# A change to a kernel

A Trainium2 kernel in Tile. Each change is traced through the code before it is run; then its result is given, and at the end why.

## The inputs

From the reference program:

~~~python
D_MODEL = 1024
BATCH = 1
SEQ = 1024
DEPTH = 2
GRID_W = 64
CTX_LEN = 256
N_EVEN = (DEPTH + 1) // 2
N_ODD = DEPTH // 2
EPS = 1e-6
ROPE_THETA = 10000.0
Q_BLOCK = 128
MOD_STD = 0.5
D_RNN = D_MODEL // 2
LRU_BLOCKS = 8
LRU_BS = D_RNN // LRU_BLOCKS
LRU_CONV_W = 4
LRU_PAD = (1, 2)
RG_C = 8.0
LRU_A_MIN = 0.9
LRU_A_MAX = 0.999
MLA_HEADS = 8
MLA_NOPE = 64
MLA_ROPE = 32
MLA_V = (D_MODEL - D_RNN) // MLA_HEADS
MLA_Q_RANK = 3 * D_MODEL // 8
MLA_KV_RANK = D_MODEL // 4
IN_AB = 2 * D_RNN + MLA_Q_RANK + MLA_KV_RANK + MLA_ROPE
DIFF_HEADS = 8
DIFF_DH = D_MODEL // (2 * DIFF_HEADS)
IN_C = 3 * D_MODEL
D_FF = 2816
FFN_CONV_W = 3
FFN_PAD = (1, 1)
kernel_name = 'hybrid_rglru_mla_diffattn_convffn_dit'
~~~

The reference program's inputs, by name, type and shape:

~~~text
x: float32 [1, 1024, 1024]
c: float32 [1, 1024]
ctx: float32 [1, 256, 1024]
c_ctx: float32 [1024]
w_mod: float32 [2, 1024, 6144]
b_mod: float32 [2, 6144]
g_norm1: float32 [2, 1024]
g_norm2: float32 [2, 1024]
w_in_ab: float32 [1, 1024, 1696]
lru_conv_w: float32 [1, 4, 512]
lru_conv_b: float32 [1, 512]
lru_gate_w: float32 [1, 2, 2, 8, 64, 64]
lru_gate_b: float32 [1, 2, 2, 512]
lru_lambda: float32 [1, 2, 512]
mla_g_q: float32 [1, 384]
mla_g_kv: float32 [1, 256]
mla_w_uq: float32 [1, 384, 768]
mla_w_ukv: float32 [1, 256, 1024]
mla_gq_nope: float32 [1, 64]
mla_gk_nope: float32 [1, 64]
mla_gq_rope: float32 [1, 32]
mla_gk_rope: float32 [1, 32]
w_out_ab: float32 [1, 1024, 1024]
w_in_c: float32 [1, 1024, 3072]
diff_gq: float32 [1, 64]
diff_gk: float32 [1, 64]
diff_lam: float32 [1, 4, 64]
diff_g_out: float32 [1, 128]
w_out_c: float32 [1, 1024, 1024]
ffn_w_up: float32 [2, 1024, 5632]
ffn_conv_w: float32 [2, 3, 2816]
ffn_conv_b: float32 [2, 2816]
ffn_w_down: float32 [2, 2816, 1024]
~~~

## The kernel

This version passes the check below. Parts that the changes do not touch are left out, as marked.

~~~python
import math
from contextlib import ExitStack
import numpy as np
import concourse.bass as bass
import concourse.bacc as bacc
import concourse.tile as tile
from concourse import mybir
from concourse.masks import make_identity
from concourse.bass_utils import run_bass_kernel_spmd
F32 = mybir.dt.float32
F32R = mybir.dt.float32r
AF = mybir.ActivationFunctionType
ALU = mybir.AluOpType
AX = mybir.AxisListType
MUL, ADD, SUB = ALU.mult, ALU.add, ALU.subtract
P = 128
D = 1024
KT = D // P
SEQ, CTX = 1024, 256
NTX, NTC = SEQ // P, CTX // P
NT = NTX + NTC
TOK = SEQ + CTX
EPS = 1e-6
DFF = 2816
NF = DFF // P
# ... lines 26 to 30 left out
FRONT0 = "n n n n q n q n q n q n q n q n q n q n q q q"
FRONT1 = """i0 r0 i0 r0 r0 r0 r0 i1 r1 r0 i1 r1 r1 r1 r1 i2 r2 r1 i2 r2 r2 r2 r2 i3 r3 r2 i3 r3 r3 r3 r3
k k k k k k k k k k k r3"""
MODS = dict(f0="", f1="", f2="", f3="", e="p4 p5 p6 p7 p8 p9")
LAM_INIT = 0.8 - 0.6 * math.exp(-0.3)
COLS = {}
# ... lines 37 to 44 left out
NCOL = _n
class K:
    def __init__(self, tc, io):
        self.tc, self.nc, self.io = tc, tc.nc, io
    def sb(self, stack, name, **kw):
        return stack.enter_context(self.tc.tile_pool(name=name, bufs=1, reuse_waits="tile", **kw))
    def ps(self, stack, name):
        return self.sb(stack, name, space=bass.MemoryType.PSUM)
    def round_to(self, eng, out, x):
        nc = self.nc
        if eng == "p":
            nc.gpsimd.tensor_scalar(out, x, 1.0, 1.0, op0=MUL, op1=MUL)
        elif eng == "a":
            nc.scalar.copy(out, x)
        else:
            nc.vector.tensor_copy(out, x)
    def rest(self, eng, out, x, hi):
        e = self.nc.gpsimd if eng == "p" else self.nc.vector
        e.tensor_tensor(out, x, hi.bitcast(F32), op=SUB)
    def unit(self, src, pool=None, bufs=4, heng="p", leng="v"):
        n = src.shape[-1]
        size = 1024 if pool is None else n
        raw = self.W.tile([P, 1024], F32, tag="wr", bufs=3, name="wr")
        self.nc.sync.dma_start(raw[:, :n], src)
        pool = pool or self.W
        hi = pool.tile([P, size], F32R, tag="wh", bufs=bufs, name="wh")
        lo = pool.tile([P, size], F32R, tag="wl", bufs=bufs, name="wl")
        self.round_to(heng, hi[:, :n], raw[:, :n])
        self.rest(leng, lo[:, :n], raw[:, :n], hi[:, :n])
        return hi, lo
    def mm3(self, out, a, b, start, stop):
        mm = self.nc.tensor.matmul
        mm(out, a[0], b[0], start=start, stop=False)
        mm(out, a[1], b[0], start=False, stop=False)
        mm(out, a[0], b[1], start=False, stop=stop)
    def rstd(self, pool, ms, n, p=P, eng="p"):
        nc = self.nc
        y = pool.tile([P, 24], F32, tag="rs_y", bufs=4, name="rs_y")[:p, :n]
        t = pool.tile([P, 24], F32, tag="rs_t", bufs=4, name="rs_t")[:p, :n]
# ... lines 84 to 93 left out
    def col(self, name, i=0, n=1):
        o, w = COLS[name]
        assert i + n <= w
        return self.cols[:, o + i:o + i + n]
    def mod_chunk_pe(self, pool, l, ch):
        nc, io = self.nc, self.io
        ps = self.PS.tile([P, 2, 512], F32, tag="p2", bufs=4, name="modps")
        raws = dict(tag="wr", bufs=3, name="wr") if pool is self.W else dict(tag="mr", bufs=6, name="mr")
        brow = pool.tile([P, 1024], F32, **raws)[0:1, :512]
        nc.sync.dma_start(brow, io["b_mod"][l:l + 1, ch * 512:(ch + 1) * 512])
        for u in range(4):
            raw = pool.tile([P, 1024], F32, **raws)
# ... lines 106 to 110 left out
        rows = self.S.tile([2, 512], F32, tag="mrow", bufs=1, name="mrow")
# ... lines 112 to 121 left out
    def mod_chunk_dve(self, pool, l, ch, nctx):
        nc, io = self.nc, self.io
        if pool is self.W:
            both = pool.tile([P, 1024], F32, tag="wh", bufs=4, name="macc")
            acc = [both[:, c * 512:(c + 1) * 512] for c in range(2)]
        else:
            acc = [pool.tile([P, 512], F32, tag=f"macc{c}", bufs=1, name="macc") for c in range(nctx)]
# ... lines 129 to 131 left out
        for u in range(4):
            raw = self.W.tile([P, 1024], F32, tag="wr", bufs=3, name="wr")
# ... lines 134 to 139 left out
        ps = self.PS.tile([P, 2, 512], F32, tag="p2", bufs=4, name="modps")
        for c in range(nctx):
            if which in (2, 5):
                nc.tensor.matmul(ps[0:1, c, :], self.ones[:, 0:1], acc[c], start=True, stop=True)
                rows = self.S.tile([2, 512], F32, tag="mrow", bufs=1, name="mrow")
                nc.vector.tensor_copy(rows[0:1, :], ps[0:1, c, :])
                nc.sync.dma_start(self.garow[l, which // 3, c][:, (ch % 2) * 512:(ch % 2 + 1) * 512], rows[0:1, :])
            else:
# ... lines 148 to 150 left out
                nc.vector.tensor_copy(self.mcol[l][:, 4 * ch:4 * ch + 4, c], ps[:, c, 0:4])
    def run(self, work, order):
        for x in order.split():
            if x in work:
                next(work[x], None)
            else:
                self.mods0(x)
    def mods0(self, place):
        for x in MODS[place].split():
            if x[0] == "p":
                self.mod_chunk_pe(self.W, 0, int(x[1:]))
            else:
                self.mod_chunk_dve(self.W, 0, int(x[1:]), 2)
    def mod_finish(self, l, half, c):
        a = self.C.tile([P, 8], F32, tag=f"A{l}{half}{c}", name="A")
        b = self.C.tile([P, 8], F32, tag=f"B{l}{half}{c}", name="B")
        o = 24 * half
        self.nc.vector.scalar_tensor_tensor(a, self.mcol[l][:, o + 8:o + 16, c], 1.0,
                                            self.col("g1" if half == 0 else "g2", 8 * l, 8), op0=ADD, op1=MUL)
        self.nc.vector.tensor_copy(b, self.mcol[l][:, o:o + 8, c])
        return a, b
    def ga(self, pool, l, half, c, tag):
        t = pool.tile([P, D], F32, tag=tag, name="ga")
        self.nc.sync.dma_start(t, self.garow[l, half, c].to_broadcast([P, D]))
        return t
    def normV(self, pool, xt, AB, v, n=P, out=None):
        nc = self.nc
        A, B = AB
        xn = xt if out is None else out
        ps = self.PS.tile([P, 2, 512], F32, tag="p2", bufs=4, name="ntp")
        psv = ps.rearrange("p a (b c) -> p (a b) c", c=P)
        ss = pool.tile([P, 1], F32, tag="ss", bufs=4, name="ss")
# ... lines 183 to 193 left out
    def normT(self, pool, xt, AB, uh, ul, c0):
        v = pool.tile([P, KT, P], F32, tag="v", bufs=2, name="v")
        self.normV(pool, xt, AB, v)
        self.split(v, uh[:, :, c0:c0 + P], ul[:, :, c0:c0 + P])
    def split(self, x, hi, lo):
        self.nc.scalar.copy(hi, x)
        self.rest("v", lo, x, hi)
    def lru_prep(self):
        nc, S = self.nc, self.S
        lam = self.col("lam", 0, 8)
        def t(nm):
            return S.tile([P, 8], F32, tag="lp_" + nm, name=nm)
        ng, e, z, z2, s = t("ng"), t("e"), t("z"), t("z2"), t("s")
        nc.vector.tensor_scalar(ng, lam, -1.0, None, op0=MUL)
        nc.vector.tensor_tensor(e, lam, ng, op=ALU.min)
        nc.scalar.activation(e, e, AF.Exp)
        nc.vector.tensor_scalar(z, e, 2.0, None, op0=ADD)
        nc.vector.reciprocal(z, z)
        nc.vector.tensor_mul(z, z, e)
        nc.vector.tensor_mul(z2, z, z)
        n = 21
        nc.vector.memset(s, 1.0 / n)
        for k in range(n - 2, 0, -2):
            nc.vector.tensor_mul(s, s, z2)
            nc.vector.tensor_scalar(s, s, 1.0 / k, None, op0=ADD)
        nc.vector.tensor_mul(s, s, z)
        nc.vector.tensor_scalar(ng, ng, 0.0, None, op0=ALU.max)
        nc.vector.scalar_tensor_tensor(s, s, 2.0, ng, op0=MUL, op1=ADD)
        self.sp8 = self.C.tile([P, 8], F32, tag="sp8", name="sp8")
        self.sp4 = self.C.tile([P, 8], F32, tag="sp4", name="sp4")
        nc.vector.tensor_scalar(self.sp8, s, -8.0, None, op0=MUL)
        nc.vector.tensor_scalar(self.sp4, s, 4.0, None, op0=MUL)
    def lru(self, L, f, xg):
        nc = self.nc
        xr, gel = xg[f]
        xc = L.tile([P, TOK], F32, tag="xc", name="xc")
        nc.vector.tensor_scalar(xc, xr, self.col("lcw", 4 * f + 1), self.col("lcb", f), op0=MUL, op1=ADD)
        for tap, sh in ((0, -1), (2, 1), (3, 2)):
            for s, e in ((0, SEQ), (SEQ, TOK)):
                o0, o1 = (s - sh, e) if sh < 0 else (s, e - sh)
                nc.vector.scalar_tensor_tensor(xc[:, o0:o1], xr[:, o0 + sh:o1 + sh], self.col("lcw", 4 * f + tap),
                                               xc[:, o0:o1], op0=MUL, op1=ADD)
        xh = L.tile([P, TOK], F32R, tag="xh", name="xh")
        xl = L.tile([P, TOK], F32R, tag="xl", name="xl")
        self.round_to("p", xh, xc)
        self.rest("v", xl, xc, xh)
        gh, gl = self.unit(self.io["gate_w"][f], pool=L, bufs=1)
        G = {}
        for d in range(2):
            for g in range(2):
                out = G[d, g] = L.tile([P, TOK], F32, tag=f"gate{d}{g}", name="gate")
                gs = slice((2 * d + g) * P, (2 * d + g + 1) * P)
                w = (gh[:, gs], gl[:, gs])
                yield
                pa = self.PS.tile([P, 2, 512], F32, tag="p2", bufs=4, name="gpa")
                if g == 0:
                    pb = self.PS.tile([P, 2, 512], F32, tag="p2", bufs=4, name="gpb")
                for o, c0, n in ((pa[:, 0, :], 0, 512), (pa[:, 1, :], 512, 512), (pb[:, g, :256], 1024, 256)):
                    self.mm3(o, w, (xh[:, c0:c0 + n], xl[:, c0:c0 + n]), True, True)
                b = self.col("lgb", (2 * d + g) * 4 + f)
                nc.scalar.activation(out[:, 0:SEQ], pa.rearrange("p a b -> p (a b)"), AF.Sigmoid, bias=b)
                nc.scalar.activation(out[:, SEQ:TOK], pb[:, g, :256], AF.Sigmoid, bias=b)
            nc.gpsimd.tensor_tensor(out, out, xc, op=MUL)
        T = [L.tile([P, TOK], F32, tag=f"h{d}", name="t") for d in range(2)]
        for d in range(2):
            nc.scalar.activation(T[d], G[d, 0], AF.Tanh, scale=self.sp4[:, 4 * d + f:4 * d + f + 1])
        for d in range(2):
            nc.scalar.activation(G[d, 0], G[d, 0], AF.Exp, scale=self.sp8[:, 4 * d + f:4 * d + f + 1])
        for d in range(2):
            nc.scalar.activation(T[d], T[d], AF.Sqrt)
        yield
        for d in range(2):
            a, i, h = G[d, 0], G[d, 1], T[d]
            nc.vector.scalar_tensor_tensor(h, a, 1.0, h, op0=ADD, op1=MUL)
            nc.vector.tensor_mul(i, i, h)
            if d == 0:
                nc.vector.tensor_tensor_scan(h[:, SEQ:], a[:, SEQ:], i[:, SEQ:], 0.0, MUL, ADD)
                nc.vector.tensor_tensor_scan(h[:, :SEQ], a[:, :SEQ], i[:, :SEQ], h[:, TOK - 1:TOK], MUL, ADD)
            else:
                def rv(t, s, e):
                    return t[:, s:e][:, ::-1]
                nc.vector.tensor_tensor_scan(rv(h, SEQ, TOK), rv(a, SEQ, TOK), rv(i, SEQ, TOK), 0.0, MUL, ADD)
                nc.vector.tensor_tensor_scan(rv(h, 0, SEQ), rv(a, 0, SEQ), rv(i, 0, SEQ), h[:, SEQ:SEQ + 1], MUL, ADD)
        nc.vector.tensor_add(T[0], T[0], T[1])
        nc.vector.tensor_mul(T[0], T[0], gel)
        nc.sync.dma_start(self.y_d[f], T[0])
    def rope(self, pool, src, Ct, St, dst, H, half, eng):
        nc = self.nc
        w = 4 * half
        A = pool.tile([P, H, w], F32, tag="ropeA", bufs=2, name="ropeA")
        B = pool.tile([P, H, w], F32, tag="ropeB", bufs=2, name="ropeB")
        bc = [P, H, w]
        eng.tensor_tensor(A, src, Ct.unsqueeze(1).to_broadcast(bc), op=MUL)
        eng.tensor_tensor(B, src, St.unsqueeze(1).to_broadcast(bc), op=MUL)
        def halves(t, x):
            return t[:, :, x * 2 * half:(x + 1) * 2 * half].rearrange("p h (y n) -> p h y n", y=2)
        for x in range(2):
            eng.tensor_tensor(halves(dst, x), halves(A, x), halves(B, x)[:, :, ::-1, :], op=ADD)
    def evacT(self, hi, lo, ps, scale):
        nc = self.nc
        if scale is None:
            nc.scalar.copy(hi, ps)
            self.rest("v", lo, ps, hi)
        else:
            nc.scalar.activation(hi, ps, AF.Copy, scale=scale)
            nc.vector.scalar_tensor_tensor(lo, ps, scale, hi.bitcast(F32), op0=MUL, op1=SUB)
    def layer0_front(self):
        nc, io, tc = self.nc, self.io, self.tc
        with ExitStack() as st:
            with ExitStack() as st1:
                U = self.sb(st1, "u0")
                u = [[U.tile([P, KT, n], F32R, tag=f"u{x}{i}", name="u") for x in range(2)]
                     for i, n in enumerate((512, 512, 256))]
                def ut(t):
                    i, j = divmod(t, 4)
                    return [x[:, :, j * P:(j + 1) * P] for x in u[i]]
                with ExitStack() as st2:
                    F = self.sb(st2, "front0")
                    for ch in (2, 3, 0, 1):
                        self.mod_chunk_pe(F, 0, ch)
                    AB = [self.mod_finish(0, 0, c) for c in range(2)]
                    xs, vs = {}, {}
                    def load(t):
                        xs[t] = F.tile([P, D], F32, tag="x", bufs=4, name="x")
                        nc.scalar.dma_start(xs[t], self.h0(t))
                    def norm(t):
                        vs[t] = F.tile([P, KT, P], F32, tag="v", bufs=2, name="v")
                        self.normV(F, xs[t], AB[t >= NTX], vs[t])
                    norms = self.staggering(range(NT), (load, 0), (norm, 1), (lambda t: self.split(vs[t], *ut(t)), 2))
                    latents = self.latents(self.sb(st, "latents", side="right"), ut)
                    work = {"n": norms, "q": latents(0), "k": latents(1)}
                    self.run(work, FRONT0)
                self.lru_prep()
                L = self.sb(st, "lru", side="right")
                def proj(f):
                    w = self.unit(io["w_in_fm"][f])
                    pa = self.PS.tile([P, 2, 512], F32, tag="p2", bufs=4, name="xpa")
                    pb = self.PS.tile([P, 2, 512], F32, tag="p2", bufs=4, name="xpb")
                    for i, o in enumerate((pa[:, 0, :], pa[:, 1, :], pb[:, 0, :256])):
                        for k in range(KT):
                            self.mm3(o, [x[:, k * P:(k + 1) * P] for x in w],
                                     [x[:, k, :] for x in u[i]], k == 0, k == KT - 1)
                    return pa.rearrange("p a b -> p (a b)"), pb[:, 0, :256]
                xg = {}
                def inputs(f):
                    pa, pb = proj(f)
                    gel = L.tile([P, TOK], F32, tag="gel", bufs=2, name="gel")
                    xr = L.tile([P, TOK], F32, tag="xr", bufs=1, name="xr")
                    nc.scalar.copy(xr[:, :SEQ], pa)
                    nc.scalar.copy(xr[:, SEQ:], pb)
                    xg[f] = (xr, gel)
                    yield
                    pa, pb = proj(4 + f)
                    nc.scalar.activation(gel[:, :SEQ], pa, AF.Gelu_apprx_tanh)
                    nc.scalar.activation(gel[:, SEQ:], pb, AF.Gelu_apprx_tanh)
                for f in range(4):
                    work[f"i{f}"], work[f"r{f}"] = inputs(f), self.lru(L, f, xg)
                with tc.manual_schedule(engines={mybir.EngineType.Activation}):
                    self.run(work, FRONT1)
            self.mla_up()
            self.mods0("e")
    def latents(self, L, ut):
        nc, io = self.nc, self.io
        weights, pss = {}, {}
        parts = (("w_in_q", 384, 2, "gq", 0, 3), ("w_in_kv", 288, 3, "gkv", 3, 2))
        def product(item):
            j, t = item
            _, n, per, _, _, _ = parts[j]
            ps = pss[item] = self.PS.tile([P, 2, 512], F32, tag="p2", bufs=4, name="latp")
            for k in range(KT):
                o = (k % per) * n
                self.mm3(ps[:, 0, :n], [x[:, k, :] for x in ut(t)], [x[:, o:o + n] for x in weights[k // per]],
                         k == 0, k == KT - 1)
        def finish(item):
            j, t = item
            _, n, _, gain, k0, nk = parts[j]
            ps = pss.pop(item)
            xn = L.tile([P, 384], F32, tag="lxn", bufs=2, name="xn")
            ss = L.tile([P, 2], F32, tag="lss", bufs=4, name="ss")
            segs = [(0, nk * P)] + ([(nk * P, 32)] if j else [])
            for i, (c, w) in enumerate(segs):
                nc.scalar.activation(xn[:, c:c + w], ps[:, 0, c:c + w], AF.Square, scale=w ** -0.5,
                                     accum_out=ss[:, i:i + 1])
            m = len(segs)
            nc.vector.tensor_scalar(ss[:, :m], ss[:, :m], EPS, None, op0=ADD)
            r = self.rstd(L, ss[:, :m], m)
            for i, (c, w) in enumerate(segs):
                nc.vector.tensor_scalar(xn[:, c:c + w], ps[:, 0, c:c + w], r[:, i:i + 1], None, op0=MUL)
            if j:
                nc.sync.dma_start(self.kr_d[t], xn[:, nk * P:nk * P + 32])
            o = L.tile([P, 2, 3, P], F32R, tag="lo", bufs=2, name="o")
            for k in range(nk):
                nc.tensor.transpose(ps[:, 1, k * P:(k + 1) * P], xn[:, k * P:(k + 1) * P], self.ident)
            for k in range(nk):
                self.evacT(o[:, 0, k, :], o[:, 1, k, :], ps[:, 1, k * P:(k + 1) * P], self.col(gain, k))
            nc.sync.dma_start(self.latT_d[t][:, :, k0:k0 + nk, :], o[:, :, :nk, :].bitcast(F32))
        def weigh(item):
            j, t = item
            wname, n, per, _, _, _ = parts[j]
            for w in range((KT + per - 1) // per if t == 0 else 0):
                weights[w] = self.unit(io[wname][w][:, :min(per, KT - w * per) * n])
        return lambda j: self.staggering([(j, t) for t in range(NT)], (weigh, 0), (product, 0), (finish, 1))
    def mla_up(self):
        nc, io = self.nc, self.io
        with ExitStack() as st:
            M = self.sb(st, "mla")
            uq = [self.unit(io["w_uq"][k]) for k in range(3)]
            ukv = [self.unit(io["w_ukv"][k], pool=M, bufs=2) for k in range(2)]
            qcol = M.tile([P, 1], F32, tag="qcol", name="qcol")
            nc.vector.tensor_scalar(qcol, self.col("gqn"), 96 ** -0.5, None, op0=MUL)
            tabs = {}
            cos = M.tile([P, NTX, 32], F32, tag="cos", name="cos")
            sin = M.tile([P, NTX, 32], F32, tag="sin", name="sin")
            nc.sync.dma_start(cos, io["rope_mla"][0])
            nc.sync.dma_start(sin, io["rope_mla"][1])
            for nm in ("mla_gq_rope", "mla_gk_rope"):
                g = M.tile([P, 32], F32, tag="g" + nm, name="g")
                nc.sync.dma_start(g, io[nm].to_broadcast([P, 32]))
                C = M.tile([P, NTX, 32], F32, tag="C" + nm, name="Ct")
                Sn = M.tile([P, NTX, 32], F32, tag="S" + nm, name="St")
# ... lines 414 to 416 left out
            def rope(t, x, nm, H, out):
                g, C, Sn = tabs[nm]
                if t < NTX:
                    self.rope(M, x, C[:, t, :], Sn[:, t, :], out, H, 8, nc.gpsimd)
                else:
                    nc.gpsimd.tensor_tensor(out, x, g.unsqueeze(1).to_broadcast([P, H, 32]), op=MUL)
            S = {}
            def load(t):
                x = M.tile([P, 2, 5, P], F32R, tag="lat", bufs=2, name="lat")
                nc.gpsimd.dma_start(x, self.latT_d[t])
                kr = M.tile([P, 1, 32], F32, tag="kr", bufs=3, name="kr")
                nc.sync.dma_start(kr[:, 0, :], self.kr_d[t])
                S[t] = (x[:, 0], x[:, 1], kr)
            def products(t):
                lh, ll, kr = S[t]
                pq = self.PS.tile([P, 2, 512], F32, tag="p2", bufs=4, name="pq")
# ... lines 433 to 436 left out
                pk = self.PS.tile([P, 2, 512], F32, tag="p2", bufs=4, name="pk")
# ... lines 438 to 441 left out
                ms = M.tile([P, 24], F32, tag="ms", bufs=2, name="ms")
                sq = M.tile([P, 8, 96], F32, tag="sq", bufs=1, name="sq")
# ... lines 444 to 446 left out
                sq2 = M.tile([P, 8, 64], F32, tag="sq2", bufs=1, name="sq2")
# ... lines 448 to 454 left out
                qs = M.tile([P, 8, 96], F32, tag="qs", bufs=2, name="qs")
                qrn = M.tile([P, 8, 32], F32, tag="qrn", bufs=2, name="qrn")
# ... lines 457 to 463 left out
                kst = M.tile([P, 8, 96], F32, tag="kst", bufs=2, name="kst")
                krn = M.tile([P, 1, 32], F32, tag="krn", bufs=2, name="krn")
                nc.vector.tensor_mul(kst[:, :, 0:64], kv4[:, :, 0:64], rq[:, 16:24].unsqueeze(2).to_broadcast([P, 8, 64]))
                vst = M.tile([P, 8, P], F32R, tag="vst", bufs=2, name="vst")
# ... lines 468 to 474 left out
            def store(t):
                self.headsT(M, S[t][0], qcol, self.q_d, t)
                self.headsT(M, S[t][1], self.col("gkn"), self.k_d, t)
            self.staggered(range(NT), (load, 0), (products, 2), (store, 3))
    def headsT(self, M, x, scale, dst, t):
        nc = self.nc
        ps = self.PS.tile([P, 2, 512], F32, tag="p2", bufs=4, name="hT")
        psv = ps.rearrange("p a (b c) -> p (a b) c", c=P)
        for h in range(8):
            nc.tensor.transpose(psv[0:96, h, :], x[:, h, :], self.ident)
        o = M.tile([96, 2, 8, P], F32R, tag="hTo", bufs=2, name="hTo")
        self.evacT(o[:, 0], o[:, 1], psv[0:96], scale[0:96])
        nc.sync.dma_start(dst[:, :, :, t * P:(t + 1) * P], o.bitcast(F32))
    def mla_attn(self):
        nc, tc = self.nc, self.tc
        with ExitStack() as st:
            A = self.sb(st, "att0")
            PS = self.ps(st, "att0p")
            heads, pairs, units = {}, {}, {}
            def load(h, what):
                H = heads.setdefault(h, {})
                if what in "qk":
                    H[what] = A.tile([96, 2, TOK], F32R, tag=what, bufs=2, name=what)
                    nc.gpsimd.dma_start(H[what], (self.q_d if what == "q" else self.k_d)[:, :, h, :])
                else:
                    H[what] = A.tile([P, NT, P], F32R, tag="v", bufs=2, name="v")
                    nc.gpsimd.dma_start(H[what], self.v_d.rearrange("(t p) h c -> p t h c", p=P)[:, :, h, :])
            def ctx(op, h):
                X = pairs.setdefault(("c", h), {})
                q, k = heads[h]["q"], heads[h]["k"]
                if op == "S":
                    X["S"] = PS.tile([P, 512], F32, tag="tp", bufs=2, name="sc")
# ... lines 507 to 510 left out
                elif op == "m":
                    X["m"] = A.tile([P, 2], F32, tag="mc", bufs=2, name="m")
                    nc.vector.tensor_reduce(X["m"], X["S"].rearrange("p (a b) -> p a b", a=2), axis=AX.X, op=ALU.max,
                                            negate=True)
                elif op == "e":
                    X["p"] = A.tile([P, 512], F32, tag="pc", bufs=1, name="p")
                    X["s"] = A.tile([P, 2], F32, tag="sc", bufs=2, name="s")
# ... lines 518 to 521 left out
                elif op == "r":
                    X["r"] = A.tile([P, 2], F32, tag="rc", bufs=2, name="r")
# ... lines 524 to 528 left out
                elif op == "T":
                    X["T"] = PS.tile([P, 512], F32, tag="tp", bufs=2, name="tc")
# ... lines 531 to 534 left out
                elif op == "h":
                    X["wh"] = A.tile([P, 512], F32R, tag="whc", bufs=1, name="wh")
                    nc.scalar.copy(X["wh"], X["T"])
                elif op == "l":
                    X["wl"] = A.tile([P, 512], F32R, tag="wlc", bufs=1, name="wl")
                    self.rest("v", X["wl"], X["T"], X["wh"])
                elif op == "V":
                    X["po"] = PS.tile([P, 512], F32, tag="tp", bufs=2, name="poc")
# ... lines 543 to 549 left out
            def out(po, h, qp):
                os = A.tile([P, 256], F32, tag="os", bufs=2, name="os")
                nc.scalar.copy(os, po[:, :256])
                for x in range(2):
                    nc.sync.dma_start(self.yb_d[h % 2, :, x, h // 2, qp * 256:(qp + 1) * 256], os[64 * x:64 * x + 64])
            def emit(op, p):
# ... lines 556 to 560 left out
                X = pairs.setdefault(p, {})
                if op[0] == "V":
                    j = int(op[1])
                    if j == 0:
                        X["po"] = PS.tile([P, 512], F32, tag="tp", bufs=2, name="po")
                    for k in range(5 * j, 5 * j + 5):
                        v = heads[h]["v"][:, k, :]
                        nc.tensor.matmul(X["po"][:, :256], v, X["wh"][:, k, :], start=(k == 0), stop=False)
                        nc.tensor.matmul(X["po"][:, :256], v, X["wl"][:, k, :], start=False, stop=(k == NT - 1))
                    return
                if op == "o":
# ... lines 572 to 575 left out
                Y = units.setdefault((p, i), {})
                if op[0] == "S":
                    c0 = 512 * "abc".index(op[1])
                    n = min(512, TOK - c0)
                    if "S" not in Y:
                        Y["S"] = PS.tile([P, 1536], F32, tag="S", bufs=2, name="S")
# ... lines 582 to 584 left out
                elif op[0] == "m":
                    Y["m"] = A.tile([P, 1], F32, tag="m", bufs=4, name="m")
                    nc.vector.tensor_reduce(Y["m"], Y["S"][:, :TOK], axis=AX.X, op=ALU.max, negate=True)
                elif op[0] == "e":
                    Y["p"] = A.tile([P, TOK], F32, tag="p", bufs=4, name="p")
                    Y["s"] = A.tile([P, 1], F32, tag="s", bufs=4, name="s")
                    nc.scalar.activation(Y["p"], Y["S"][:, :TOK], AF.Exp, bias=Y["m"], accum_out=Y["s"])
                elif op[0] == "r":
                    Y["r"] = A.tile([P, 1], F32, tag="r", bufs=4, name="r")
# ... lines 594 to 596 left out
                elif op[0] == "h":
                    if "wh" not in X:
                        X["wh"] = A.tile([P, NT, 256], F32R, tag="wh", bufs=2, name="wh")
                        X["wl"] = A.tile([P, NT, 256], F32R, tag="wl", bufs=2, name="wl")
# ... lines 601 to 605 left out
                else:
                    g = int(op[1])
                    n = min(4, NT - 4 * g)
                    if op[0] == "T":
                        Y["T", g] = PS.tile([P, 512], F32, tag="tp", bufs=2, name="tp")
# ... lines 611 to 614 left out
                    if "wf" not in X:
                        X["wf"] = A.tile([P, NT, 256], F32, tag="wf", bufs=2, name="wf")
                    nc.scalar.copy(X["wf"][:, 4 * g:4 * g + n, i * P:(i + 1) * P],
                                   Y["T", g][:, :n * P].rearrange("p (a b) -> p a b", b=P))
            for w in "kqv":
                load(0, w)
            with tc.manual_schedule():
                self.pipeline(ORDER0, 32, 4, {1: "k", 2: "q", 3: "v"}, load, emit)
    def pipeline(self, order, npair, per, loads, load, emit):
        order = [(op, int(lag)) for op, lag in (x.split(":") for x in order.split())]
        for step in range(npair + max(lag for _, lag in order)):
            h, i = divmod(step, per)
            if i in loads and h + 1 < npair // per:
                load(h + 1, loads[i])
            for op, lag in order:
                if 0 <= step - lag < npair:
                    emit(op, step - lag)
    def out_proj(self, l, w_name, tiles, get_yT, ntok):
        nc, io = self.nc, self.io
        with ExitStack() as st:
            O = self.sb(st, f"out{l}")
            us = [self.unit(io[w_name][k * P:(k + 1) * P, :], pool=None if k < 4 else O) for k in range(KT)]
            gas = [self.ga(O, l, 0, c, f"ga{c}") for c in range(2 if l == 0 else 1)]
            y, h = {}, {}
            def load(t):
                y[t] = get_yT(O, t)
            def mod(t):
                if l == 0 and t < 2:
                    self.mod_chunk_dve(O, 0, 10 + t, 2)
            def product(t):
                xt = O.tile([P, D], F32, tag="x", bufs=2, name="x")
                nc.sync.dma_start(xt, (self.h0 if l == 0 else self.h1)(t))
                ps = self.PS.tile([P, 2, 512], F32, tag="p2", bufs=4, name="ops")
                for b in range(2):
                    for k in range(KT):
                        self.mm3(ps[:, b, :], y[t][k], [x[:, b * 512:(b + 1) * 512] for x in us[k]], k == 0, k == KT - 1)
                h[t] = O.tile([P, D], F32, tag="tmp", bufs=3, name="tmp")
                nc.vector.tensor_mul(h[t], ps.rearrange("p a b -> p (a b)"), gas[t >= NTX])
                nc.gpsimd.tensor_tensor(h[t], h[t], xt, op=ADD)
                nc.sync.dma_start(self.hm_d[t], h[t])
            def norm(t):
                n = min(P, ntok + 2 - t * P)
                if n > 0:
                    xn = O.tile([P, D], F32, tag="xn", bufs=2, name="xn")
                    self.normV(O, h[t], self.AB2[0], self.vT[:, :, t * P:t * P + n], n, xn)
            self.staggered(tiles, (load, 0), (product, 1), (norm, 2), (mod, 4))
    def staggering(self, items, *stages):
        items = list(items)
        for s in range(len(items) + max(lag for _, lag in stages)):
            for fn, lag in stages:
                if 0 <= s - lag < len(items):
                    fn(items[s - lag])
            yield
    def staggered(self, items, *stages):
        for _ in self.staggering(items, *stages):
            pass
    def yT0(self, O, t):
        nc = self.nc
        c = slice(t * P, (t + 1) * P)
        raw = [O.tile([P, 4, P], F32, tag=f"yr{j}", bufs=2, name="yr") for j in range(2)]
        nc.sync.dma_start(raw[0], self.y_d.rearrange("k p t -> p k t")[:, :, c])
        part = O.tile([P, 2, 4, P], F32, tag="yp", bufs=2, name="yp")
# ... lines 677 to 679 left out
        for j in range(2):
            h = O.tile([P, 4, P], F32R, tag=f"yh{j}", bufs=2, name="yh")
            l = O.tile([P, 4, P], F32R, tag=f"yl{j}", bufs=2, name="yl")
# ... lines 683 to 685 left out
    def ffn(self, l, chunks, dst, mod_fn=None, after=None):
        nc, io = self.nc, self.io
        with ExitStack() as st:
            F = self.sb(st, f"ffn{l}")
            AB = self.AB2
            gas = None
            keep = F.tile([P, NF], F32, tag="keep", name="keep")
            mods = list(mod_fn or [])
            todo = []
            for ci, segs in enumerate(chunks):
# ... lines 696 to 698 left out
                uh = [F.tile([P, 642], F32R, tag=f"uh{k}", name="uh") for k in range(KT)]
                ul = [F.tile([P, 642], F32R, tag=f"ul{k}", name="ul") for k in range(KT)]
# ... lines 701 to 705 left out
                for t0 in toks:
                    ht = F.tile([P, D], F32, tag="ht", bufs=5, name="ht")
# ... lines 708 to 710 left out
                def pieces(n):
                    if n <= 512:
                        return [(0, n)]
                    a = (n // 2 + 1) // 2 * 2
                    return [(0, a), (a, n - a)]
                groups = [2] * (NF // 2)
                f0 = 0
                for gi, gn in enumerate(groups):
                    hs = []
                    for f in range(f0, f0 + gn):
                        wa = self.unit(io["ffn_up"][l, f])
                        wg = self.unit(io["ffn_up"][l, NF + f])
                        pg = self.PS.tile([P, 2, 512], F32, tag="p2", bufs=4, name="pg")
                        pa = self.PS.tile([P, 2, 512], F32, tag="p2", bufs=4, name="pa")
# ... lines 725 to 731 left out
                        g = F.tile([P, 644], F32, tag="g", bufs=2, name="g")
# ... lines 733 to 752 left out
                        gc = F.tile([P, 644], F32, tag="gc", bufs=2, name="gc")
# ... lines 754 to 760 left out
                        hh = F.tile([P, 640], F32R, tag="hh", bufs=4, name="hh")
                        hl = F.tile([P, 640], F32R, tag="hl", bufs=4, name="hl")
                        hv = F.tile([P, 640], F32, tag="hv", bufs=1, name="hv")
# ... lines 764 to 771 left out
                        hs.append((hh, hl))
                    us = [self.unit(io["ffn_down"][l, f * P:(f + 1) * P, :], pool=F, bufs=2) for f in range(f0, f0 + gn)]
                    for i, t0 in enumerate(toks):
                        ps = self.PS.tile([P, 2, 512], F32, tag="p2", bufs=4, name="dps")
# ... lines 776 to 779 left out
                        tmp = F.tile([P, D], F32, tag="dtmp", bufs=2, name="dtmp")
# ... lines 781 to 791 left out
    def layer1_front(self):
        nc, io = self.nc, self.io
        with ExitStack() as st:
            U = self.sb(st, "u1")
            u = [[U.tile([P, KT, P], F32R, tag=f"u{x}{t}", name="u") for x in range(2)] for t in range(NT)]
            AB = [self.mod_finish(1, 0, c) for c in range(2)]
            with ExitStack() as st2:
                M = self.sb(st2, "proj1")
                vs = {}
                def load(t):
                    if t < 5:
                        vs[t] = M.tile([P, KT, P], F32, tag="x", bufs=2, name="x")
                        nc.sync.dma_start(vs[t], self.v1_d[t])
                    else:
                        vs[t] = M.tile([P, D], F32, tag="x", bufs=2, name="x")
                        nc.scalar.dma_start(vs[t], self.h1(t))
                def norm(t):
                    if t >= 5:
                        v = M.tile([P, KT, P], F32, tag="v", bufs=1, name="v")
                        self.normV(M, vs[t], AB[t >= NTX], v)
                        vs[t] = v
                    self.split(vs[t], *u[t])
                def table(nm):
                    cos = M.tile([P, NTX, 64], F32, tag="cos", name="cos")
                    sin = M.tile([P, NTX, 64], F32, tag="sin", name="sin")
                    nc.sync.dma_start(cos, io["rope_diff"][0])
                    nc.sync.dma_start(sin, io["rope_diff"][1])
                    g = M.tile([P, 64], F32, tag="g", bufs=2, name="g")
# ... lines 820 to 825 left out
                    return cos, sin, g
                pss, weights, gains = {}, {}, {}
                order = (4, 5, 2, 3, 0, 1)
                def weigh(blk):
                    weights[blk] = [self.unit(io["w_in_c"][blk, w], pool=M if blk % 2 else None) for w in range(4)]
                def project(item):
                    blk, t = item
                    if t == 5 and blk != order[-1]:
                        weigh(order[order.index(blk) + 1])
                    us = weights[blk]
                    ps = pss[item] = self.PS.tile([P, 2, 512], F32, tag="p2", bufs=4, name="pj")
                    for k in range(KT):
                        o = (k % 2) * 512
                        self.mm3(ps[:, 0, :], [x[:, k, :] for x in u[t]],
                                 [x[:, o:o + 512] for x in us[k // 2]], k == 0, k == KT - 1)
                def finish(item):
# ... lines 842 to 848 left out
                    if blk >= 4:
                        vst = M.tile([P, 512], F32, tag="qo", bufs=2, name="vst")
# ... lines 851 to 853 left out
                    sq = M.tile([P, 8, 64], F32, tag="sq", bufs=1, name="sq")
                    p3 = ps[:, 0, :].rearrange("p (h d) -> p h d", d=64)
                    nc.scalar.activation(sq, p3, AF.Square)
                    ms = M.tile([P, 8], F32, tag="ms", bufs=2, name="ms")
# ... lines 858 to 860 left out
                    qn = M.tile([P, 8, 64], F32, tag="qn", bufs=2, name="qn")
                    nc.vector.tensor_mul(qn, p3, r.unsqueeze(2).to_broadcast([P, 8, 64]))
                    qo = M.tile([P, 8, 64], F32, tag="qo", bufs=2, name="qo")
# ... lines 864 to 870 left out
                    o = M.tile([P, 2, 4, P], F32R, tag="qT", bufs=2, name="qT")
                    self.evacT(o[:, 0], o[:, 1], ps[:, 1, :].rearrange("p (h t) -> p h t", t=P), None)
                    hs = slice(4 * (blk % 2), 4 * (blk % 2) + 4)
                    for x in range(2):
                        for m in range(2):
                            dst = self.dk_d[:, hs, x, m, row] if blk >= 2 else self.dq_d[x, :, hs, m, row]
                            nc.sync.dma_start(dst, o[64 * m:64 * m + 64, x].bitcast(F32))
                weigh(4)
                items = [(blk, t) for blk in order for t in range(NT if blk >= 2 else NTX)]
                first = (lambda f: lambda item: f(item[1]) if item[0] == 4 else None)
                self.staggered(items, (first(load), 0), (first(norm), 1), (project, 2), (finish, 3))
    def lam_prep(self):
        nc, S = self.nc, self.S
        raw = self.W.tile([P, 1024], F32, tag="wr", bufs=3, name="lv")
# ... lines 885 to 888 left out
        s = S.tile([P, 2], F32, tag="lsm", name="lsm")
        nc.vector.reduce_sum(s, pr, axis=AX.X)
        nc.scalar.activation(s, s, AF.Exp)
        self.nlam = self.C.tile([P, 1], F32, tag="nlam", name="nlam")
        nc.vector.tensor_sub(self.nlam, s[:, 1:2], s[:, 0:1])
        nc.vector.tensor_scalar(self.nlam, self.nlam, -LAM_INIT, None, op0=ADD)
        self.gout = self.C.tile([P, 1], F32, tag="gouts", name="gouts")
        nc.vector.tensor_scalar(self.gout, self.col("gout"), 1.0 - LAM_INIT, None, op0=MUL)
    def diff_attn(self):
        nc, tc = self.nc, self.tc
        with ExitStack() as st:
            A = self.sb(st, "att1")
            PS = self.ps(st, "att1p")
            s0 = A.tile([P, 8, NTX], F32, tag="s0", name="s0")
            heads, units = {}, {}
            def load(h, what):
                H = heads.setdefault(h, {})
                if what == "k":
                    H["k"] = A.tile([P, 2, 2, TOK], F32R, tag="k", bufs=2, name="k")
                    for a in range(2):
                        nc.gpsimd.dma_start(H["k"][64 * a:64 * a + 64], self.dk_d[:, h])
                elif what == "q":
                    H["q"] = A.tile([P, 2, SEQ], F32R, tag="q", bufs=2, name="q")
                    nc.gpsimd.dma_start(H["q"], self.dq_d.rearrange("x d h m t -> (x d) h m t")[:, h])
                else:
                    H["v"] = A.tile([P, NT, P], F32, tag="v", bufs=2, name="v")
                    nc.sync.dma_start(H["v"], self.dv_d.rearrange("(t p) c -> p t c", p=P)[:, :, h * P:(h + 1) * P])
            def emit(op, p):
# ... lines 917 to 919 left out
                Y = units.setdefault((p, i), {})
                if op[0] == "S":
                    m, j = int(op[1]), "abc".index(op[2])
                    c0, n = 512 * j, min(512, TOK - 512 * j)
                    if ("S", m) not in Y:
                        Y["S", m] = PS.tile([P, 1536], F32, tag="S", bufs=2, name="S")
# ... lines 926 to 928 left out
                elif op[0] == "m":
                    m = int(op[1])
                    Y["m", m] = A.tile([P, 1], F32, tag=f"m{m}", bufs=4, name="m")
                    nc.vector.tensor_reduce(Y["m", m], Y["S", m][:, :TOK], axis=AX.X, op=ALU.max, negate=True)
                elif op[0] == "e":
                    m = int(op[1])
                    Y["p", m] = A.tile([P, TOK], F32, tag=f"p{m}", bufs=4 - m, name="p")
                    if m:
                        Y["s"] = A.tile([P, 1], F32, tag="s", bufs=4, name="s")
                    nc.scalar.activation(Y["p", m], Y["S", m][:, :TOK], AF.Exp, bias=Y["m", m],
                                         accum_out=Y["s"] if m else s0[:, h, t:t + 1])
                elif op[0] == "s":
                    Y["r"] = A.tile([P, 1], F32, tag="r", bufs=4, name="r")
                    nc.vector.reciprocal(Y["r"], Y["s"])
                    Y["tt"] = A.tile([P, 1], F32, tag="tt", bufs=4, name="tt")
# ... lines 944 to 948 left out
                elif op[0] == "T":
                    g = int(op[1])
                    Y["T", g] = PS.tile([P, 512], F32, tag="tp", bufs=2, name="tp")
                    for k in range(min(4, NT - 4 * g)):
                        nc.tensor.transpose(Y["T", g][:, k * P:(k + 1) * P],
                                            Y["p", 0][:, (4 * g + k) * P:(4 * g + k + 1) * P], self.ident)
                elif op[0] == "h":
                    g = int(op[1])
                    n = min(4, NT - 4 * g)
                    if "w" not in Y:
                        Y["w"] = A.tile([P, TOK], F32, tag="w", bufs=4, name="w")
                    c = slice(4 * g * P, (4 * g + n) * P)
                    nc.scalar.copy(Y["w"][:, c], Y["T", g][:, :n * P])
                elif op[0] == "V":
                    j = int(op[1])
                    if j == 0:
                        Y["po"] = PS.tile([P, 512], F32, tag="tp", bufs=2, name="po")
                    for k in range(5 * j, 5 * j + 5):
                        nc.tensor.matmul(Y["po"][:, :P], Y["w"][:, k * P:(k + 1) * P], heads[h]["v"][:, k, :],
                                         start=(k == 0), stop=(k == NT - 1))
                else:
                    os = A.tile([P, P], F32, tag="os", bufs=2, name="os")
                    nc.scalar.copy(os, Y["po"][:, :P])
                    nc.sync.dma_start(self.do_d[t * P:(t + 1) * P, h * P:(h + 1) * P], os)
            for w in "kqv":
                load(0, w)
            with tc.manual_schedule():
                self.pipeline(ORDER1, 32, 4, {1: "k", 2: "q", 3: "v"}, load, emit)
            nc.vector.scalar_tensor_tensor(self.es0, s0.rearrange("p h t -> p t h"), EPS,
                                           s0.rearrange("p h t -> p t h"), op0=MUL, op1=MUL)
    def yT1(self, O, t):
        nc = self.nc
        o = O.tile([P, 8, P], F32, tag="yr", bufs=2, name="yr")
        nc.sync.dma_start(o, self.do_d[t * P:(t + 1) * P, :].rearrange("p (h d) -> p h d", d=P))
        sq = O.tile([P, 8, P], F32, tag="ysq", bufs=1, name="ysq")
        nc.scalar.activation(sq, o, AF.Square)
        ms = O.tile([P, 8], F32, tag="yms", bufs=2, name="yms")
# ... lines 986 to 989 left out
        ps = self.PS.tile([P, 2, 512], F32, tag="p2", bufs=4, name="otp")
# ... lines 991 to 993 left out
        h = O.tile([P, KT, P], F32R, tag="yh", bufs=2, name="yh")
        l = O.tile([P, KT, P], F32R, tag="yl", bufs=2, name="yl")
        self.evacT(h, l, psv, self.gout)
        return [(h[:, k, :], l[:, k, :]) for k in range(KT)]
    def build(self, stop=99):
        nc, tc, io = self.nc, self.tc, self.io
        with ExitStack() as st:
            self.C = self.sb(st, "const")
            self.S = self.sb(st, "small")
            self.W = self.sb(st, "weights")
            DR = self.sb(st, "scratch", space=bass.MemoryType.DRAM)
            for nm, shape in (("q_d", (96, 2, 8, TOK)), ("k_d", (96, 2, 8, TOK)),
# ... lines 1006 to 1008 left out
                setattr(self, nm, DR.tile(list(shape), F32, tag=nm, name=nm))
            self.latT_d = [DR.tile([P, 2, 5, P], F32, tag=f"lt{t}", name="lt") for t in range(NT)]
            self.kr_d = [DR.tile([P, 32], F32, tag=f"kr{t}", name="kr") for t in range(NT)]
            self.hm_d = [DR.tile([P, D], F32, tag=f"hm{t}", name="hm") for t in range(NT)]
            self.h1_d = [DR.tile([P, D], F32, tag=f"h1{t}", name="h1") for t in range(NT)]
            self.v1_d = [DR.tile([P, KT, P], F32, tag=f"v1{t}", name="v1") for t in range(5)]
            self.garow = {(l, h, c): DR.tile([1, D], F32, tag=f"ga{l}{h}{c}", name=f"ga{l}{h}{c}")
                          for l in range(2) for h in range(2) for c in range(2)}
            C = self.C
            self.ident = C.tile([P, P], F32, name="ident")
            make_identity(nc, self.ident)
            self.ones = C.tile([P, 2], F32, name="ones")
            nc.vector.memset(self.ones, 1.0)
            self.mhalf = C.tile([P, 24], F32, name="mhalf")
            nc.vector.memset(self.mhalf, -0.5)
            self.cols = C.tile([P, NCOL], F32, name="cols")
            nc.sync.dma_start(self.cols, io["cols"])
            self.mcol = [C.tile([P, 48, 2], F32, tag=f"mcol{l}", name="mcol") for l in range(2)]
            self.es0 = C.tile([P, NTX, 8], F32, name="es0")
            self.sc = C.tile([P, KT, 2], F32, name="sc")
            for c, nm in enumerate(("c", "cc")):
                v = self.col(nm, 0, 8)
                nc.scalar.activation(self.sc[:, :, c], v, AF.Sigmoid)
                nc.vector.tensor_mul(self.sc[:, :, c], self.sc[:, :, c], v)
            self.h0 = lambda t: io["x"][t * P:(t + 1) * P, :] if t < NTX else io["ctx"][(t - NTX) * P:(t - NTX + 1) * P, :]
            self.h1 = lambda t: self.h1_d[t]
            out = io["out"]
            with ExitStack() as s2:
                self.PS = self.ps(s2, "psA")
                self.layer0_front()
# ... lines 1039 to 1041 left out
            with ExitStack() as s2:
                self.PS = self.ps(s2, "psB")
                self.vT = self.sb(s2, "vT0").tile([P, KT, 642], F32, name="vT")
                self.AB2 = [self.mod_finish(0, 1, c) for c in range(2)]
                self.out_proj(0, "w_out_ab", range(NT), self.yT0, 640)
                mods = [(lambda F, ch=ch: self.mod_chunk_dve(F, 1, ch, 2 if ch < 4 else 1)) for ch in range(12)]
                def after(F, ci):
                    if ci == 0:
                        return [lambda i=i: self.norm_next(F, self.hm_d[5 + i], self.AB2[i >= 3], i) for i in range(5)]
                    AB = self.mod_finish(1, 0, 0)
                    def norm1(i):
                        self.norm_next(F, self.h1_d[i], AB, i)
                        nc.sync.dma_start(self.v1_d[i], self.vT[:, :, i * P:(i + 1) * P])
                    return [lambda i=i: norm1(i) for i in range(5)]
# ... lines 1056 to 1062 left out
            with ExitStack() as s2:
                self.PS = self.ps(s2, "psC")
                self.vT = self.sb(s2, "vT1").tile([P, KT, 514], F32, name="vT")
                self.AB2 = [self.mod_finish(1, 1, 0)]
                self.out_proj(1, "w_out_c", range(NTX), self.yT1, 512)
                def after(F, ci):
                    return [lambda i=i: self.norm_next(F, self.hm_d[4 + i], self.AB2[0], i) for i in range(4)] if ci == 0 else []
                self.ffn(1, [[(0, 512, 0, 1)], [(512, 512, 1, 0)]], lambda t0: out[0, t0:t0 + P, :], None, after)
    def norm_next(self, F, src, AB, i):
        x = F.tile([P, D], F32, tag="x2", bufs=1, name="x2")
        self.nc.sync.dma_start(x, src)
        self.normV(F, x, AB, self.vT[:, :, i * P:(i + 1) * P])
def layout(i):
    def c(a):
        return np.ascontiguousarray(a)
    def colv(v):
        return np.asarray(v).reshape(-1, P).T
# ... lines 1080 to 1115 left out
    cl = np.tile(np.arange(64, dtype=f), rows)
# ... lines 1117 to 1126 left out
def kernel(**inputs):
    arrays = layout({k: np.asarray(v) for k, v in inputs.items()})
    nc = bacc.Bacc("TRN2", target_bir_lowering=False, num_devices=1)
    io = {k: nc.dram_tensor(k, v.shape, F32, kind="ExternalInput").ap() for k, v in arrays.items()}
    io["out"] = nc.dram_tensor("out_0_dram", (1, SEQ, D), F32, kind="ExternalOutput").ap()
    with tile.TileContext(nc, schedule_with_timeline_sim=True) as tc:
        K(tc, io).build()
    r = run_bass_kernel_spmd(nc, [arrays], core_ids=[0])
    return r.results[0]["out_0_dram"]
~~~

## The check

Each version is built for the chip and then run in the instruction-level simulator with its race detector on. The run must end, and the outputs must be finite and agree with the reference within bounds. A version can fail by a data race, a semaphore race, a deadlock, NaN or inf, wrong values, a read of memory that it has not written, or a refusal by the build. The simulator fills memory that was never written with NaN and refuses most reads of bytes that still belong to an earlier tile. Tile gives a tile its slot at its first write; tiles of one tag take their slots in the order in which the code first writes them, while other ready work may be reordered; a deadlock over slots is found when the kernel is built.

## Change 1, to the kernel above

~~~diff
--- before.py
+++ after.py
@@ -28,9 +28,9 @@
 ORDER1 = """e0b:1 oa:2 S1aa:0 S1ca:0 S1ba:0 T1b:2 T2b:2 h1b:2 m1a:0 S0aa:0 smb:1 S0ca:0 S0ba:0 pab:1 T0a:1 pbb:1 m0a:0 h2b:2 e1a:0
 V0b:2 h0a:1 S1ab:0 e0a:0 sma:0 S1cb:0 paa:0 S1bb:0 V1b:2 pba:0 ob:2 T1a:1 h1a:1 S0ab:0 T2a:1 S0cb:0 m1b:0 h2a:1 e1b:0 S0bb:0
 T0b:1 V0a:1 h0b:1 m0b:0 V1a:1"""
-FRONT0 = "n n n n q n q n q n q n q n q n q n q n q q q"
-FRONT1 = """i0 r0 i0 r0 r0 r0 r0 i1 r1 r0 i1 r1 r1 r1 r1 i2 r2 r1 i2 r2 r2 r2 r2 i3 r3 r2 i3 r3 r3 r3 r3
-k k k k k k k k k k k r3"""
+FRONT0 = "n n n q n q n q n q n q n q n q n q n q q q q"
+FRONT1 = "w0 i0 w1 r0 i0 r0 r0 r0 r0 i1 w2 r1 r0 i1 r1 r1 r1 r1 i2 w3 r2 r1 i2 r2 r2 r2 r2 i3 r3 k r2 i3 r3 r3 r3 r3"
+FRONT2 = "k k k k k k k k k k k k r3"
 MODS = dict(f0="", f1="", f2="", f3="", e="p4 p5 p6 p7 p8 p9")
 LAM_INIT = 0.8 - 0.6 * math.exp(-0.3)
 COLS = {}
@@ -325,8 +325,13 @@
                     self.run(work, FRONT0)
                 self.lru_prep()
                 L = self.sb(st, "lru", side="right")
+                weights = {}
+                def weigh(f):
+                    for g in (f, 4 + f):
+                        weights[g] = self.unit(io["w_in_fm"][g])
+                    yield
                 def proj(f):
-                    w = self.unit(io["w_in_fm"][f])
+                    w = weights[f]
                     pa = self.PS.tile([P, 2, 512], F32, tag="p2", bufs=4, name="xpa")
                     pb = self.PS.tile([P, 2, 512], F32, tag="p2", bufs=4, name="xpb")
                     for i, o in enumerate((pa[:, 0, :], pa[:, 1, :], pb[:, 0, :256])):
@@ -347,9 +352,10 @@
                     nc.scalar.activation(gel[:, :SEQ], pa, AF.Gelu_apprx_tanh)
                     nc.scalar.activation(gel[:, SEQ:], pb, AF.Gelu_apprx_tanh)
                 for f in range(4):
-                    work[f"i{f}"], work[f"r{f}"] = inputs(f), self.lru(L, f, xg)
-                with tc.manual_schedule(engines={mybir.EngineType.Activation}):
+                    work[f"w{f}"], work[f"i{f}"], work[f"r{f}"] = weigh(f), inputs(f), self.lru(L, f, xg)
+                with tc.manual_schedule(engines={mybir.EngineType.Activation, mybir.EngineType.DVE}):
                     self.run(work, FRONT1)
+                self.run(work, FRONT2)
             self.mla_up()
             self.mods0("e")
     def latents(self, L, ut):
@@ -392,7 +398,7 @@
             wname, n, per, _, _, _ = parts[j]
             for w in range((KT + per - 1) // per if t == 0 else 0):
                 weights[w] = self.unit(io[wname][w][:, :min(per, KT - w * per) * n])
-        return lambda j: self.staggering([(j, t) for t in range(NT)], (weigh, 0), (product, 0), (finish, 1))
+        return lambda j: self.staggering([(j, t) for t in range(NT)], (weigh, 0), (product, 1), (finish, 2))
     def mla_up(self):
         nc, io = self.nc, self.io
         with ExitStack() as st:
~~~

### Trace

1. The diff, hunk by hunk.
   - `FRONT0`: new order of the "n" (norms) and "q" (latents(0)) steps. They fill `u`, tags `u00`..`u12`, and PSUM tag `p2`.
   - `FRONT1`/`FRONT2`: new items w0..w3. One "k" moves into `FRONT1`; the remaining k's and the last r3 move to `FRONT2`.
   - `layer0_front`: a generator `weigh(f)` makes the two units f and 4+f (tags `wr` 3, `wh` 4, `wl` 4), and `proj` reads `weights[f]`.
   - The manual schedule now also covers DVE. `FRONT2` runs outside it.
   - `latents`: lags go from (0, 0, 1) to (0, 1, 2).

2. Slots of `wh` and `wl` (4 each). w0 makes units 0 and 4, w1 makes 1 and 5, so all four slots are full.
   - The order is `w0 i0 w1 r0 i0 r0 r0 r0 r0 i1 w2`. Before w2 both i0 steps are emitted, so proj(0) and proj(4) have their matmuls in the code. Units 2 and 6 take those slots.
   - w3 follows the second i1 and the first i2, so the slots of units 1 and 5 have had their last readers.
   - The "k" after `i3 r3` makes 3 units in the slots of 2, 6 and 3. The readers are i2 first, i2 second and i3 first, all emitted. Unit 7 keeps its slot until the second i3.
   - No slot cycle appears.

3. Names. Does `weights` in `layer0_front` clash with `weights` in `latents`? The latter is a local of `latents`, captured by its own closures. `weights[f]` and `weights[4 + f]` are set in w_f before i_f for every f. Closed.

4. The rotation of raw tiles, `tag="wr", bufs=3`: each raw is read by `round_to` on GpSimd and by `rest` on DVE right after its load. The fourth raw waits only on those two. Closed.

5. Does the manual order on DVE deadlock?
   - DVE now runs in code order. Each DVE instruction waits on work emitted earlier: `rest` of w2 waits for the matmuls of the second i0. Those wait for `p2` slots released by ACT reads of earlier tiles, which ACT also runs in code order.
   - The `xr` tile (bufs=1) is rewritten by i1 after the first r0 has emitted its reads in `xc`.
   - The first r1 rewrites `xc`. The last `nc.gpsimd.tensor_tensor(out, out, xc, op=MUL)` of r0 is emitted within r0's fifth step, before r1.
   - All waits point backward in the code, so no cycle is seen.

6. Counts in `FRONT1` and `FRONT2`.
   - `lru` needs six nexts: four gate yields, one before the scans, one to end. r0: one, then four, then one, so six. r1 and r2 match. r3: one, four in `FRONT1`, one in `FRONT2`, six.
   - `inputs` needs two, and each i has two.
   - k now needs 10 + 2 = 12 steps. `FRONT1` gives one and `FRONT2` twelve. The thirteenth meets `next(work[x], None)` and does nothing.

7. Counts of q in `FRONT0`. The generator has 10 + 2 = 12 steps. The new string is n n n, then eight pairs "q n", then q q q q. That gives 12 q's, enough: finish(9) comes at s = 11.

8. Counts of n in `FRONT0`. The norms generator has stages `(load, 0), (norm, 1), (split, 2)` over `range(NT)` with NT = 10, so s runs 0..11 and 12 steps are needed.
   - Old string: n n n n, eight pairs "q n", q q q, hence 4 + 8 = 12 n's. This agrees with the passing code.
   - New string, grouped in fours: (n n n q) (n q n q) (n q n q) (n q n q) (n q n q) (q q q). The n's are 3 + 8 = 11. Both strings have 23 tokens: an n was lost and a q added.
   - So s reaches only 10. At s = 10: load none, norm(9), split(8). Step s = 11, which holds split(9), is never run.

9. Is split(9) emitted elsewhere? "n" does not occur in `FRONT1` or `FRONT2`, and `run` drives the generators only by token. `MODS` holds no such work. `self.split(vs[t], *ut(t))` is the only printed writer of `u`. For t = 9, `divmod(9, 4)` gives i = 2, j = 1, which is columns 128:256 of the tiles `u02` and `u12`. These stay unwritten, while columns 0:128 are written by split(8), so the tiles do hold a slot.

10. Who reads them?
    - The q's: q number k comes after k + 2 n's while the pairs last. product(t) is at q number t + 2. product(0) is at q2, after 4 n's, and split(0) is at the third n. A middle trip, product(4), is at q6 after 8 n's, with split(4) at the seventh. product(8) is at q10, after 11 n's, and split(8) is at the eleventh.
    - product(9) is at q11 and needs the twelfth n, which is missing. Its `[x[:, k, :] for x in ut(t)]` reads columns 128:256 of both tiles as the stationary operand.
    - Later `proj` reads `x[:, k, :]` over all 256 columns of `u[2]`, and the k products read tile 9 too.
    - Nothing orders or supplies these bytes, on any schedule.

11. What do those bytes hold? Pool `u0` is opened in `layer0_front` before the `front0` pool, so its bytes have had no printed earlier owner. They are never-written memory, which the simulator fills with NaN. Any NaN downstream would be a consequence of the same read.

12. PSUM use after the lag change: product and finish stay one step apart, as before, so the `p2` rotation of 4 is unaffected. Lines left out of `normV` and `rstd` do not bear on the count of n steps.

13. Weighing. Slots, names and manual ordering close. The fault that remains is certain on every schedule: `FRONT0` advances the norms 11 times where 12 are needed, and product(9) reads the second half of `u[2]` without a writer. The expected first failure is this read of unwritten memory. A report of it as NaN is the nearest alternative.

Verdict before the run: it reads memory that it has not written, or goes out of bounds (chance of passing: 15 in 100).

### Result

The version read memory that it had not written, or went out of bounds.

~~~text
RuntimeError: Attempt to read data for sbuf tensor u_157 (id: 18) accessed memory that's uninitialized
~~~

## Trying a fix

Steps 8 to 10 found this: `FRONT0` has 11 "n" where the norms generator needs 12. The message's `u_157` is then likely `u02` or `u12`, whose columns 128:256 only split(9) writes; the number names neither. The repair must supply the twelfth "n" before product(9).

~~~diff
--- before.py
+++ after.py
@@ -29,5 +29,5 @@
 V0b:2 h0a:1 S1ab:0 e0a:0 sma:0 S1cb:0 paa:0 S1bb:0 V1b:2 pba:0 ob:2 T1a:1 h1a:1 S0ab:0 T2a:1 S0cb:0 m1b:0 h2a:1 e1b:0 S0bb:0
 T0b:1 V0a:1 h0b:1 m0b:0 V1a:1"""
-FRONT0 = "n n n q n q n q n q n q n q n q n q n q q q q"
+FRONT0 = "n n n q n q n q n q n q n q n q n q n q n q q q"
 FRONT1 = "w0 i0 w1 r0 i0 r0 r0 r0 r0 i1 w2 r1 r0 i1 r1 r1 r1 r1 i2 w3 r2 r1 i2 r2 r2 r2 r2 i3 r3 k r2 i3 r3 r3 r3 r3"
 FRONT2 = "k k k k k k k k k k k k r3"
~~~

The string becomes three n's, nine "q n" pairs and three q's: 12 n's and 12 q's. Product(9), at the eleventh q, now follows split(9). One norm more before a q keeps the `p2` rotation of 4 as it was. The remaining risk is a fault that the first one hid, such as a cycle between the manual DVE order and the slots; the order of `FRONT1`, recounted, shows none. Chance of passing: 88 in 100.

The patched version passed the check.

The run confirms that the twelfth "n" is enough: no second fault showed behind the first, although nothing was run on a chip. The patch cures the fault, since `split(9)` now writes its bytes before they are read. It gives up no part of the change; the one extra step only stands before the tenth "q". That step is not "One norm more", as the try puts it: at s = 11 only `split(9)` runs, which takes no `p2` tile, so the rotation is indeed unchanged. An "n" directly before the eleventh "q" would supply the same bytes in time.

## Why change 1 failed

The rule comes from `staggering`: a generator needs as many steps as items plus the largest lag, here 10 + 2, and `run` advances it only by its token. Before the change, `FRONT0` had 4 + 8 = 12 "n", and they were placed so that every `split` was emitted before its product.

A chip would be harmed too: token tile 9 would enter `latents` and `proj` as whatever SBUF held, never as the normalised input (not run).

The trace in hindsight. The cause was reached rightly, by steps 8 and 9. The result settles the alternative left open in step 13: the report is an uninitialized read, not NaN.

Step 5 is false in one place: "Those wait for `p2` slots released by ACT reads". The second i0's two tiles take slots last held by `latp` tiles, which DVE's `scalar_tensor_tensor` in `evacT` also reads. Those reads stand earlier in the code, so its conclusion of no cycle holds, and the patched version built and passed with the manual DVE order in place. The counts of 12 "q", of 13 "k" for 12 steps and of six steps per r recount correctly.

To carry over. When a string of tokens advances staggered generators, count each token against the number of items plus the largest lag; too few tokens silently drop the last stage, as `split` for tile 9 here.
